# A change to a kernel

A Trainium2 kernel in raw Bass. Each change is traced through the code before it is run; then its result is given, and at the end why.

## The inputs

From the reference program:

~~~python
D_MODEL = 2048
BATCH = 1
SEQ = 256
DEPTH = 2
N_MIXERS = 2
RMS_EPS = 1e-6
LN_EPS = 1e-5
CONV_WIDTH = 31
DA_HEADS = 8
DA_HEAD_DIM = D_MODEL // (2 * DA_HEADS)
DA_V_DIM = 2 * DA_HEAD_DIM
ROPE_THETA = 500000.0
ROT_DIM = DA_HEAD_DIM // 4
Q_BLOCK = 128
D_FF = 5504
FFN_CONV_WIDTH = 3
N_CONF = (DEPTH + 1) // 2
N_ATTN = DEPTH // 2
kernel_name = "hybrid_conformer_diffattn_convffn"
_drawn_inputs = setup_inputs
def setup_inputs(seed: int = 0) -> dict:
    key = jax.random.key(seed)
    ks = jax.random.split(key, 32)
    f32 = jnp.float32
    D, F = D_MODEL, D_FF
    def nrm(k, shape, scale):
        return jax.random.normal(k, shape, f32) * scale
    x = jax.random.normal(ks[0], (BATCH, SEQ, D), f32)
    positions = jnp.broadcast_to(jnp.arange(SEQ, dtype=jnp.int32)[None, :], (BATCH, SEQ))
    return {
        "x": x,
        "positions": positions,
        "norm_mix": 1.0 + nrm(ks[1], (DEPTH, D), 0.01),
        "norm_ffn": 1.0 + nrm(ks[2], (DEPTH, D), 0.01),
        "norm_final": 1.0 + nrm(ks[3], (D,), 0.01),
        "conv_w_in": nrm(ks[4], (N_CONF, D, 2 * D), D ** -0.5),
        "conv_b_in": nrm(ks[5], (N_CONF, 2 * D), 0.01),
        "conv_dw": nrm(ks[6], (N_CONF, CONV_WIDTH, D), CONV_WIDTH ** -0.5),
        "conv_dw_b": nrm(ks[7], (N_CONF, D), 0.01),
        "conv_ln_g": 1.0 + nrm(ks[8], (N_CONF, D), 0.01),
        "conv_ln_b": nrm(ks[9], (N_CONF, D), 0.01),
        "conv_w_out": nrm(ks[10], (N_CONF, D, D), D ** -0.5),
        "conv_b_out": nrm(ks[11], (N_CONF, D), 0.01),
        "attn_w_qkv": nrm(ks[12], (N_ATTN, D, 2 * DA_HEADS * DA_HEAD_DIM * 2 + DA_HEADS * DA_V_DIM), D ** -0.5),
        "attn_lq1": nrm(ks[13], (N_ATTN, DA_HEAD_DIM), 0.1),
        "attn_lk1": nrm(ks[14], (N_ATTN, DA_HEAD_DIM), 0.1),
        "attn_lq2": nrm(ks[15], (N_ATTN, DA_HEAD_DIM), 0.1),
        "attn_lk2": nrm(ks[16], (N_ATTN, DA_HEAD_DIM), 0.1),
        "attn_subln_g": 1.0 + nrm(ks[17], (N_ATTN, DA_V_DIM), 0.01),
        "attn_w_o": nrm(ks[18], (N_ATTN, DA_HEADS * DA_V_DIM, D), (DA_HEADS * DA_V_DIM) ** -0.5),
        "ffn_w_gate": nrm(ks[19], (DEPTH, D, F), D ** -0.5),
        "ffn_w_up": nrm(ks[20], (DEPTH, D, F), D ** -0.5),
        "ffn_dw": nrm(ks[21], (DEPTH, FFN_CONV_WIDTH, F), FFN_CONV_WIDTH ** -0.5),
        "ffn_dw_b": nrm(ks[22], (DEPTH, F), 0.01),
        "ffn_w_down": nrm(ks[23], (DEPTH, F, D), F ** -0.5),
    }
def setup_inputs(seed=0):
    import zlib
    import numpy as np
    out = dict(_drawn_inputs(seed))
    spreads = {}
    factors = {'norm_mix': 5.653,
     'norm_ffn': 6.009,
     'norm_final': 34.613,
     'conv_b_in': 5.719,
     'conv_ln_g': 5.95,
     'conv_ln_b': 5.543,
     'conv_b_out': 9.286,
     'attn_lq1': 64.0,
     'attn_lk1': 51.52,
     'attn_subln_g': 64.0,
     'ffn_dw_b': 8.0,
     'conv_dw_b': 6.0,
     'attn_lq2': 5.556,
     'attn_lk2': 6.058}
    for name, (base, spread) in spreads.items():
        noise = np.random.default_rng([zlib.crc32(name.encode()), seed]).standard_normal(out[name].shape)
        drawn = base * np.exp(spread * noise) if base else spread * noise
        out[name] = __import__('jax').numpy.asarray(drawn.astype(out[name].dtype))
    for name, factor in factors.items():
        out[name] = (out[name] * factor).astype(out[name].dtype)
    return out
~~~

## The kernel

This version passes the check below. Parts that the changes do not touch are left out, as marked.

~~~python
from contextlib import ExitStack
import numpy as np
import concourse.bass as bass
from concourse import mybir
P = 128
F32 = mybir.dt.float32
F32R = mybir.dt.float32r
I32 = mybir.dt.int32
ALU = mybir.AluOpType
ACT = mybir.ActivationFunctionType
AX = mybir.AxisListType
HEADS = 8
# ... lines 13 to 59 left out
class Steps:
# ... lines 61 to 68 left out
    def mark(self, instruction):
        instruction.then_inc(self.sem, 1)
        self.k += 1
        return self.k
    def value(self, k):
        return self.base + self.i * self.per + k
    def wait(self, k=None):
        self.engine.wait_ge(self.sem, self.value(self.k if k is None else k))
def trunk(nc, x_in, positions, norm_mix, norm_ffn, norm_final, conv_w_in, conv_b_in, conv_dw, conv_dw_b,
          conv_ln_g, conv_ln_b, conv_w_out, conv_b_out, attn_w_qkv, attn_lq1, attn_lk1, attn_lq2, attn_lk2,
          attn_subln_g, attn_w_o, ffn_w_gate, ffn_w_up, ffn_dw, ffn_dw_b, ffn_w_down, rope_rows, dft_rows, out):
    _, T, D = x_in.shape
    F = ffn_w_gate.shape[2]
    STACK = conv_dw.shape[0]
    TAPS = STACK // 3 - 1
    FTAPS = ffn_dw.shape[1]
    KD, KF, TB = D // P, F // P, T // P
# ... lines 86 to 88 left out
    SCALE = float(P) ** -0.5
    ROT = 32
    assert T == 256 and TB == 2 and KD == 16 and D == HEADS * 2 * P and F % P == 0 and KF % 2 == 1
    WIDE = 4 * P
    KB = BLOCK_TILES // 4
    CH = D // WIDE
    ND = (KF + KB - 1) // KB
    NB = {"conv_in": KD // KB, "conv_out": KD // KB, "down0": ND, "v": KD // KB, "wo": KD // KB, "down1": ND}
    B, C = {}, {}
    blocks = units = 0
    for name, nb, ncks in [("conv_in", 2 * CH * KD // KB, 2 * CH * TB), ("conv_out", CH * KD // KB, CH * TB), ("up0", 2 * KF, 2 * KF),
                           ("down0", CH * ND, CH * TB), ("qk", 2 * KD, 2 * KD), ("v", CH * KD // KB, CH * TB),
                           ("wo", CH * KD // KB, CH * TB), ("up1", 2 * KF, 2 * KF), ("down1", CH * ND, CH * TB)]:
# ... lines 102 to 110 left out
    SHORT = {B[name] + ND * c + ND - 1 for name in ("down0", "down1") for c in range(CH)}
    def depth(n):
        return KF - KB * (ND - 1) if n in SHORT else KB
# ... lines 114 to 118 left out
    for name, count in [("up0", 2 * KF), ("qk", 2 * KD), ("v", 0), ("up1", 2 * KF)]:
        CORR[name], n = n, n + count
    GATE = {"up0": 0, "up1": KF}
    BATCH = 1
    OPER, n = {}, 0
    for name, count in [("x", KD), ("norm", KD // BATCH), ("conv_out", KD), ("up0", KF), ("down0", KD), ("attn", KD),
                        ("wo", KD), ("up1", KF)]:
        OPER[name], n = n, n + count
    OPER["end"] = n
    STAT = {name: n for n, name in enumerate(["input", "conv_out", "down0", "wo", "down1"])}
    with ExitStack() as ctx:
        def sb(name, shape, dt=F32, stack=ctx):
            return stack.enter_context(nc.sbuf_tensor("sb_" + name, shape, dt))
# ... lines 132 to 154 left out
        scaled = sb("scaled", [P, 2, T])
# ... lines 156 to 159 left out
        par_f = sb("par_f", [P, 2, 4 * KF])
        subln = sb("subln", [P, 2])
        rope_c = sb("rope_c", [ROT, 2])
        cos_t = sb("cos_t", [ROT, T])
        sin_t = sb("sin_t", [ROT, T])
        lam_neg = sb("lam_neg", [P, 1])
        warm = sb("warm", [P, 2])
        const = sb("const", [P, 3])
# ... lines 168 to 171 left out
        conv_mem = ExitStack()
        conv_op = sb("conv_op", [P, KD, 2 * T], F32R, stack=conv_mem)
        conv_mem.close()
        conv_mem = ExitStack()
        glu_op = sb("glu_op", [P, TB, 2, WIDE], F32R, stack=conv_mem)
        prod_op = sb("prod_op", [P, TB, 2, 2, WIDE], F32R, stack=conv_mem)
        prod = sb("prod", [P, TB * 2, WIDE], stack=conv_mem)
        in_rows = sb("in_rows", [P, 2, 2, WIDE], stack=conv_mem)
        tap_rows = sb("tap_rows", [P, 2, D], stack=conv_mem)
        dft_hi = sb("dft_hi", [P, 6, P], F32R, stack=conv_mem)
        dft_lo = sb("dft_lo", [P, 6, P], F32R, stack=conv_mem)
        conv = sb("conv", [P, TB, D], stack=conv_mem)
        prev_op = sb("prev_op", [STACK, WIDE], F32R, stack=conv_mem)
        prev_dft = sb("prev_dft", [STACK, 2, P], F32R, stack=conv_mem)
        rows_c = sb("rows_c", [2 * KD + 2, P], stack=conv_mem)
# ... lines 187 to 193 stand in the diff
        lam_prod = sb("lam_prod", [P, 2, P], stack=start_mem)
        lam_sum = sb("lam_sum", [P, 8], stack=start_mem)
        lam_exp = sb("lam_exp", [P, 8], stack=start_mem)
        rows_d = sb("rows_d", [2 * KD, P], stack=start_mem)
# ... lines 198 to 210 left out
        rot = sb("rot", [ROT, 2, T], stack=attn_mem)
# ... lines 212 to 221 left out
        sin_r = sb("sin_r", [ROT, T], stack=attn_mem)
# ... lines 223 to 228 left out
        hidden = sb("hidden", [P, KF, 2 * T], F32R)
# ... lines 230 to 237 left out
        par_d_loaded, par_c_loaded, par_f_loaded, rope_loaded, lam_loaded, stored = map(
            sem, ["par_d_loaded", "par_c_loaded", "par_f_loaded", "rope_loaded", "lam_loaded", "stored"])
# ... lines 240 to 242 left out
        gate_ready, gate_acted = sem("gate_ready"), sem("gate_acted")
        value_ready, operand_hi, operand_ready = map(sem, ["value_ready", "operand_hi", "operand_ready"])
# ... lines 245 to 249 left out
        par_turned, par_kept = sem("par_turned"), sem("par_kept")
        x_turned, in_rows_loaded, dft_loaded, taps_loaded = map(
            sem, ["x_turned", "in_rows_loaded", "dft_loaded", "taps_loaded"])
        dft_high, dft_ready, taps_turned, taps_kept = map(sem, ["dft_high", "dft_ready", "taps_turned", "taps_kept"])
# ... lines 254 to 257 left out
        prod_ready, prod_high, prod_split, inverse_done, conv_kept = map(
            sem, ["prod_ready", "prod_high", "prod_split", "inverse_done", "conv_kept"])
# ... lines 260 to 265 left out
        angle_ready, angle_abs, angle_acted, lam_summed, lam_exped = map(
            sem, ["angle_ready", "angle_abs", "angle_acted", "lam_summed", "lam_exped"])
# ... lines 268 to 270 left out
        dve_step, pool_step = sem("dve_step"), sem("pool_step")
# ... lines 272 to 281 left out
        value_t = [t[:, :, :].rearrange("p a t -> p (a t)") for t in (summed, scaled)]
        block = ctx.enter_context(nc.Block())
        @block.sync
        def _(sp):
# ... lines 286 to 304 left out
            def up(base, layer):
                with sp.Fori(0, KF // 2) as i:
                    up_turn(i, base, layer)
                up_turn(KF // 2, base, layer, 1)
# ... lines 309 to 346 left out
            sp.dma_start(rope_c[:, :], rope_rows).then_inc(rope_loaded, 16)
            sp.dma_start(pos_i[:, :], positions[0:1, :].to_broadcast([ROT, T])).then_inc(rope_loaded, 16)
# ... lines 349 to 360 left out
            for layer in range(2):
                sp.dma_start(rows_f[layer * KF:(layer + 1) * KF, 0:FTAPS, :],
                             ffn_dw[layer].rearrange("k (c p) -> c k p", p=P)).then_inc(par_f_loaded, 16)
                sp.dma_start(rows_f[layer * KF:(layer + 1) * KF, FTAPS, :],
# ... lines 365 to 378 left out
            up(B["up0"], 0)
            wide("down0", down_r[0])
# ... lines 381 to 400 left out
        def _(pool):
# ... lines 402 to 406 left out
            nc.gpsimd.memset(mask[:, :, :], 0.0).then_inc(consts_ready, 1)
            pool.wait_ge(consts_ready, 4)
            for b in (0, 2):
                nc.gpsimd.affine_select(out=mask[:, b, :], in_=mask[:, b, :], compare_op=ALU.is_ge,
# ... lines 411 to 417 stand in the diff
            pool.wait_ge(rope_loaded, 32)
            own.mark(nc.gpsimd.tensor_copy(quot[:, :], pos_i[:, :]))
# ... lines 420 to 425 stand in the diff
                own.wait()
# ... lines 427 to 435 stand in the diff
            own.wait()
            nc.gpsimd.tensor_scalar(quot[:, :], ang[:, :], -1.0, None, ALU.mult).then_inc(angle_ready, 1)
            own.done()
        @block.scalar
        def _(act):
            act.dma_start(rows_d[:, :], norm_mix.rearrange("l (c p) -> (l c) p", p=P)).then_inc(par_d_loaded, 16)
            act.dma_start(stage[:, 0, WIDE:2 * WIDE], conv_w_in[0][P:2 * P, D:D + WIDE]).then_inc(tile_landed[1], 16)
            def warm_up(func, at=0):
                nc.scalar.activation(warm[:, at:at + 1], const[:, 0:1], func)
            def hi(i, n, h):
# ... lines 446 to 449 left out
                elif h == 0 or first < 2:
# ... lines 451 to 463 left out
            def operand(i, dst, src, scale, oper):
                nc.scalar.activation(dst, src, ACT.Copy, scale=scale).then_inc(operand_hi, 1)
# ... lines 466 to 471 left out
            def rms_root(n):
                act.wait_ge(sq_ready, n + 1)
                nc.scalar.activation(row_scale[:, n, :], sq_sum[:, n, :], ACT.Sqrt, bias=const[:, 0:1],
                                     scale=1.0 / D).then_inc(root_ready, 1)
# ... lines 476 to 509 left out
            def keep_conv(c, b, banks, at_bank=0):
# ... lines 511 to 513 left out
                nc.scalar.activation(conv[:, b, WIDE * c:WIDE * (c + 1)], banks[:, at_bank + b, :], ACT.Copy).then_inc(conv_kept, 1)
# ... lines 515 to 519 left out
            def keep_taps(n):
                act.wait_ge(taps_turned, n + 1)
                nc.scalar.activation(tap_rows[0:HALF, n % 2, WIDE * (n // 2):WIDE * (n // 2 + 1)],
                                     aux[0:HALF, n % BANKS, :], ACT.Copy).then_inc(taps_kept, 1)
            act.wait_ge(par_kept, 1)
# ... lines 525 to 534 left out
            for at in range(len(ORDER["conv_in"]) - 1):
# ... lines 536 to 557 left out
                    prod_hi(c - 1, j - 3)
                hi(0, (0, at + 2), 1)
                if at < 2:
                    x_hi(at + 2)
# ... lines 562 to 572 stand in the diff
            prod_hi(last, 0)
            keep_conv(last - 1, 1, acc)
            prod_hi(last, 1)
            keep_conv(last, 0, acc, TB)
            hi(0, (0, B["conv_out"] + 1), 0)
            warm_up(ACT.Sqrt)
            for b in range(TB):
                act.wait_ge(ln_ready, b + 1)
                nc.scalar.activation(ln_root[:, b:b + 1], ln_mean[:, b, 1:2], ACT.Sqrt,
                                     bias=const[:, 1:2]).then_inc(ln_rooted, 1)
            warm_up(ACT.Silu, 1)
            def norm_quarter(q):
                for k in range(4 * q, 4 * q + 4):
# ... lines 586 to 588 left out
                    nc.scalar.activation(corr[:, k % BANKS, :], aux[:, k % BANKS, 0:T], ACT.Silu,
                                         bias=par_c[:, KD + k:KD + k + 1], scale=par_c[:, k:k + 1]).then_inc(ln_silu, 1)
# ... lines 591 to 600 left out
            def project(name, gain, ahead=2, norm=None):
                n, ends = STAT[name], ENDS[name]
                for at in range(CH * NB[name]):
# ... lines 604 to 608 left out
                        squares(n, before, C[name])
                    if ahead <= at + 2 and m + 2 < BLOCKS:
                        hi(0, (0, m + 2), 0)
                    if before is not None and gain is not None:
# ... lines 613 to 618 stand in the diff
                    squares(n, CH - 1, C[name])
                    norm_hi(n, CH - 1, gain)
                    rms_root(n)
            def hidden_high(i, name, e):
                act.wait_ge(value_ready, GATE[name] + 2 * i + e + 1)
                operand(i, hidden[:, 2 * i + e, 0:T], acted[:, e, :], 1.0, 0)
            def up_turn(i, name, layer, first=None, pairs=2):
                for e in range(pairs):
# ... lines 627 to 632 left out
                    elif first is None:
# ... lines 634 to 636 left out
                    act.wait_ge(gate_ready, GATE[name] + 2 * i + e + 1)
                    nc.scalar.activation(acted[:, e, :], scaled[:, e, :], ACT.Silu,
                                         bias=par_f[:, layer, bass.ds(FTAPS * KF + f, 1)]).then_inc(gate_acted, 1)
                    copy_corr(i, B[name], 2 * e + 1, C[name] + 2 * e + 1, 0)
                    hi(i, (4, n + 3), 1)
            def up(name, layer, before):
                up_turn(0, name, layer, before)
                warm_up(ACT.Silu)
                with act.Fori(1, KF // 2) as i:
                    up_turn(i, name, layer)
                up_turn(KF // 2, name, layer, pairs=1)
                hidden_high(KF // 2, name, 0)
            project("conv_out", 2, norm=norm_quarter)
            up("up0", 0, "conv_out")
            project("down0", 1)
            def exps(i):
                for e in range(2):
                    for b in range(TB):
                        if e == 0 and b == 0:
                            act.wait_ge(biased, i)
                        lo, up_ = (0, P) if b == 0 else (P, 3 * P)
                        nc.scalar.activation(expo[:, e, lo:up_], score[:, e, lo:up_], ACT.Exp,
                                             bias=biases[:, 2 * e + b:2 * e + b + 1], scale=SCALE,
# ... lines 660 to 676 left out
            def root_of(i, e):
                act.wait_ge(o_stat, 2 * i + e + 1)
                nc.scalar.activation(o_rms[:, e, :], aux[:, 3 - 3 * e, 0:T], ACT.Sqrt, bias=const[:, 0:1],
                                     scale=1.0 / (2 * P)).then_inc(o_root, 1)
# ... lines 681 to 688 left out
            def v_turn(i, first):
                for j in range(4):
# ... lines 691 to 696 left out
                    elif first and j == 3:
                        keep_probs(HEADS)
                    elif j == 0 and not first:
                        squares_of(i - 1, 0)
                        squares_of(i - 1, 1)
                    elif j == 1 and not first:
                        root_of(i - 1, 0)
                        root_of(i - 1, 1)
                    elif j == 2 and not first:
# ... lines 706 to 723 left out
            for b in range(TB):
# ... lines 725 to 729 left out
                nc.scalar.activation(row_scale[:, n, b:b + 1], sq_sum[:, n, b:b + 1], ACT.Sqrt, bias=const[:, 0:1],
                                     scale=1.0 / D).then_inc(root_ready, 1)
                if b == 0:
# ... lines 733 to 735 left out
                    nc.scalar.activation(rows, rows, ACT.Copy, scale=row_scale[:, n, 0:1]).then_inc(row_scaled[0], 1)
                else:
                    act.wait_ge(rms_ready, len(STAT) + 1)
                    rows = resid[:, 1, D - 2 * WIDE:D - WIDE]
                    nc.scalar.activation(rows, rows, ACT.Copy, scale=row_scale[:, n, 1:2]).then_inc(third_scaled, 1)
        @block.vector
        def _(dve):
            own = Steps(dve, dve_step)
            def lo(i, n, h):
                per, first = n
                size, off = columns(first)[h], h * columns(first)[0]
                dve.wait_ge(hi_ready, 2 * per * i + 2 * first + h + 1)
                slot = (2 * first + h) % PIECES
                nc.vector.tensor_tensor(w_lo[:, slot, 0:size], stage[:, first % STAGES, off:off + size],
                                        w_hi[:, slot, 0:size].bitcast(F32), ALU.subtract).then_inc(lo_ready, 1)
            def chunk_sum(dst, i, chunk_n, corr_n):
                dve.wait_ge(corr_ready, 4 * i + corr_n + 1)
                nc.vector.tensor_tensor(dst, acc[:, chunk_n % BANKS, 0:T], corr[:, chunk_n % BANKS, :],
                                        ALU.add).then_inc(evacuated, 1)
                dve.wait_ge(evacuated, 4 * i + chunk_n + 1 + BANKS)
            def low_part(dst, src, scale, count):
                dve.wait_ge(operand_hi, count)
                nc.vector.scalar_tensor_tensor(out=dst[:, T:2 * T], in0=src, scalar=scale,
                                               in1=dst[:, 0:T].bitcast(F32), op0=ALU.mult,
                                               op1=ALU.subtract).then_inc(operand_ready, 1)
            def row_squares(n):
                dve.wait_ge(squared, TB * CH * (n + 1))
                nc.vector.tensor_reduce(sq_sum[:, n, :], sq_parts[:, n, :, :], AX.X, ALU.add).then_inc(sq_ready, 1)
            def row_scales(n, last=False):
# ... lines 765 to 767 left out
                if not last:
                    for b in range(TB):
                        nc.vector.tensor_scalar(diag_row[:, b, :], ident[:, :], row_scale[:, n, b:b + 1], None,
                                                ALU.mult).then_inc(diag_row_ready, 1)
            def rms(n):
                dve.wait_ge(stat_ready, n)
                own.mark(nc.vector.tensor_copy(rms_t[:, :], aux[:, 3, T:2 * T]))
# ... lines 775 to 777 left out
            nc.vector.memset(const[:, 0:1], RMS_EPS).then_inc(const_ready, 1)
            nc.vector.memset(const[:, 1:2], LN_EPS).then_inc(const_ready, 1)
            nc.vector.memset(const[:, 2:3], float(np.pi / 2)).then_inc(const_ready, 1)
            def keep(n, dst, src):
                dve.wait_ge(par_turned, n + 1)
                nc.vector.tensor_copy(dst, src).then_inc(par_kept, 1)
            dve.wait_ge(consts_ready, CONSTS)
            keep(0, par_d[:, 0:2 * KD], acc[:, 0, 0:2 * KD])
            dve.wait_ge(par_kept, 1)
# ... lines 787 to 797 left out
            def keep_gate(c):
                dve.wait_ge(in_rows_loaded, 16 * 2 * (c + 1))
                dve.wait_ge(pieces_done, 2 * (8 * c + 4))
                for b in range(TB):
                    nc.vector.scalar_tensor_tensor(out=gate_t[b], in0=acc[:, b, :], scalar=row_scale[:, 0, b:b + 1],
                                                   in1=in_rows[:, c % 2, 0, :], op0=ALU.mult,
                                                   op1=ALU.add).then_inc(evacuated, 1)
            def glu(c):
                for b in range(TB):
# ... lines 807 to 810 left out
                    nc.vector.scalar_tensor_tensor(out=value_t[b], in0=acc[:, TB + b, :], scalar=row_scale[:, 0, b:b + 1],
                                                   in1=in_rows[:, c % 2, 1, :], op0=ALU.mult,
                                                   op1=ALU.add).then_inc(evacuated, 1)
# ... lines 814 to 817 left out
                    nc.vector.tensor_tensor(value_t[b], value_t[b], gate_t[b], ALU.mult).then_inc(glu_ready, 1)
# ... lines 819 to 827 left out
            def multiply(c, b):
                for m in range(2):
# ... lines 830 to 832 left out
                    nc.vector.tensor_tensor(prod[0:HALF, 2 * b + m, :], aux[0:HALF, 2 * b + m, :],
                                            tap_rows[0:HALF, m, WIDE * c:WIDE * (c + 1)],
                                            ALU.mult).then_inc(prod_ready, 1)
# ... lines 836 to 841 left out
            def keep_params():
# ... lines 843 to 845 left out
                for k in range(FTAPS + 1):
                    ins = nc.vector.tensor_copy(par_f[:, :, k * KF:(k + 1) * KF],
                                                aux[:, 0, k * 2 * KF:(k + 1) * 2 * KF
                                                    ].rearrange("p (l f) -> p l f", l=2))
                ins.then_inc(par_kept, 1)
                dve.wait_ge(par_kept, 3)
                own.mark(nc.vector.tensor_scalar(subln[:, :], par_c[:, 2 * KD:2 * KD + 2], 1.0 - LAMBDA_INIT, None,
                                                 ALU.mult))
            def measure_conv(c, b):
# ... lines 855 to 857 left out
                else:
                    dve.wait_ge(conv_kept, TB * c + b + 1)
# ... lines 860 to 875 left out
            lo(0, (0, 0), 1)
            x_lo(0, [2, 3])
            x_lo(1)
            lo(0, (0, 1), 0)
            lo(0, (0, 1), 1)
            for at in range(len(ORDER["conv_in"]) - 1):
                c, j = divmod(at, 8)
                lo(0, (0, at + 2), 0)
# ... lines 884 to 890 left out
                    glu(c - 1)
                if c > 0 and j in (3, 4):
                    multiply(c - 1, j - 3)
                    prod_lo(c - 1, j - 3)
# ... lines 895 to 903 stand in the diff
                    nc.vector.memset(prod[:, :, :], 0.0).then_inc(prod_cleared, 1)
                if at == 7:
                    dve.wait_ge(dft_high, 2)
                    nc.vector.tensor_tensor(dft_lo[:, 0:4, :], dft_in[:, 0:4, :], dft_hi[:, 0:4, :].bitcast(F32),
                                            ALU.subtract).then_inc(dft_ready, 1)
                    nc.vector.tensor_tensor(prev_dft[64:STACK, :, :], dft_in[64:STACK, 4:6, :],
                                            prev_dft[64:STACK, :, :].bitcast(F32), ALU.subtract).then_inc(dft_ready, 1)
                if at == 6:
                    dve.wait_ge(lam_loaded, 64)
                    own.mark(nc.vector.tensor_tensor(lam_prod[:, :, :], lam_rows[:, 0:2, :], lam_rows[:, 2:4, :], ALU.mult))
                    own.wait()
                    nc.vector.tensor_reduce(lam_sum[:, 0:2], lam_prod[:, :, :], AX.X, ALU.add).then_inc(lam_summed, 1)
                if at == 7:
                    dve.wait_ge(lam_exped, 1)
# ... lines 918 to 926 stand in the diff
                multiply(last, b)
                prod_lo(last, b)
            for b in range(TB):
                measure_conv(last - 1, b)
# ... lines 931 to 936 left out
            for b in range(TB):
                dve.wait_ge(ln_rooted, b + 1)
                own.mark(nc.vector.reciprocal(ln_root[:, b:b + 1], ln_root[:, b:b + 1]))
            for q, first, count in ((0, 0, 2), (0, 2, 2), *((q, 4 * q, 4) for q in range(1, CH))):
                for b in range(TB):
                    if first == 0:
                        own.wait(b + 1)
                    elif q == CH - 1:
                        dve.wait_ge(conv_kept, TB * last + b + 1)
                    cols = conv[:, b, P * first:P * (first + count)]
                    nc.vector.tensor_scalar(cols, cols, ln_mean[:, b, 0:1], ln_root[:, b:b + 1], ALU.subtract,
                                            ALU.mult).then_inc(ln_scaled, 1)
                if q == 1:
                    for k in range(2):
                        norm_split(k)
                    lo(0, (0, B["conv_out"] + 1), 0)
                if q == 2:
                    for k in range(2, 4):
                        norm_split(k)
                    lo(0, (0, B["conv_out"] + 1), 1)
# ... lines 957 to 960 left out
            def add_bias(c):
                dve.wait_ge(bias_loaded, 16)
                for b in range(TB):
                    ins = nc.vector.tensor_tensor(resid[:, b, WIDE * c:WIDE * (c + 1)],
                                                  resid[:, b, WIDE * c:WIDE * (c + 1)],
                                                  bias_rows[:, WIDE * c:WIDE * (c + 1)], ALU.add)
                    own.mark(ins)
            def evict(name, c, at):
                dve.wait_ge(pieces_done, 2 * (B[name] + at + 1))
                for b in range(TB):
                    cols = resid[:, b, WIDE * c:WIDE * (c + 1)]
                    unit = C[name] + TB * c + b
                    nc.vector.tensor_tensor(cols, acc[:, unit % BANKS, :], cols, ALU.add).then_inc(evacuated, 1)
# ... lines 974 to 978 left out
            def regain(c):
                dve.wait_ge(gain_loaded, 16)
                dve.wait_ge(squared, TB * (CH * STAT["down1"] + c + 1))
                for b in range(TB):
                    cols = resid[:, b, WIDE * c:WIDE * (c + 1)]
                    nc.vector.tensor_tensor(cols, cols, gain_rows[:, WIDE * c:WIDE * (c + 1)],
                                            ALU.mult).then_inc(gained, 1)
            def project(name, gain, bias=False, ahead=2, norm=None):
                ends = ENDS[name]
                if bias:
                    own.turn(0, TB * CH)
                for at in range(CH * NB[name]):
# ... lines 991 to 994 left out
                    if ahead <= at + 2 and m + 2 < BLOCKS:
                        lo(0, (0, m + 2), 0)
                    if before is not None and gain is not None:
                        norm_low(name, before, gain)
                    if at in ends and (gain is not None or ends[at] < CH - 1):
# ... lines 1000 to 1005 stand in the diff
                        add_bias(at)
                        if at == CH - 1:
                            own.wait()
# ... lines 1009 to 1015 left out
            def up_turn(i, name, layer, first=None, pairs=2):
                for e in range(pairs):
                    n = B[name] + 2 * e
                    f = 2 * i + e
                    lo(i, (4, n + 2), 0)
                    dve.wait_ge(corr_ready, 4 * i + CORR[name] + 2 * e + 1)
                    nc.vector.tensor_tensor(summed[:, 0, :], acc[:, (C[name] + 2 * e) % BANKS, 0:T],
                                            corr[:, (C[name] + 2 * e) % BANKS, :], ALU.add).then_inc(evacuated, 1)
                    lo(i, (4, n + 2), 1)
# ... lines 1025 to 1028 left out
                    elif first is None:
                        hidden_low(i - 1, name, 1)
                    dve.wait_ge(evacuated, 4 * i + C[name] + 2 * e + 1 + BANKS)
                    own.mark(nc.vector.tensor_tensor(gate_in[:, e, FPAD:FPAD + T], summed[:, 0, :], rms_t[:, :],
                                                     ALU.mult))
                    own.wait()
                    for k in range(FTAPS):
                        x = gate_in[:, e, k:k + T]
                        w = par_f[:, layer, bass.ds(k * KF + f, 1)]
                        if k == 0:
                            own.mark(nc.vector.tensor_scalar(scaled[:, e, :], x, w, None, ALU.mult))
                            own.wait()
                        else:
                            ins = nc.vector.scalar_tensor_tensor(out=scaled[:, e, :], in0=x, scalar=w,
                                                                 in1=scaled[:, e, :], op0=ALU.mult, op1=ALU.add)
                            if k < FTAPS - 1:
                                own.mark(ins)
# ... lines 1046 to 1048 left out
                    lo(i, (4, n + 3), 0)
                    dve.wait_ge(corr_ready, 4 * i + CORR[name] + 2 * e + 2)
                    nc.vector.tensor_tensor(summed[:, 1, :], acc[:, (C[name] + 2 * e + 1) % BANKS, 0:T],
                                            corr[:, (C[name] + 2 * e + 1) % BANKS, :],
                                            ALU.add).then_inc(evacuated, 1)
                    lo(i, (4, n + 3), 1)
                    dve.wait_ge(evacuated, 4 * i + C[name] + 2 * e + 2 + BANKS)
                    own.mark(nc.vector.tensor_tensor(summed[:, 1, :], summed[:, 1, :], rms_t[:, :], ALU.mult))
                    dve.wait_ge(gate_acted, GATE[name] + 2 * i + e + 1)
                    own.wait()
                    nc.vector.tensor_tensor(acted[:, e, :], acted[:, e, :], summed[:, 1, :],
                                            ALU.mult).then_inc(value_ready, 1)
            def up(name, layer, before):
# ... lines 1062 to 1065 left out
                with dve.Fori(1, KF // 2) as i:
                    own.turn(i - 1, 2 * steps)
                    up_turn(i, name, layer)
                own.done(KF // 2 - 1)
                own.turn(0, steps)
                up_turn(KF // 2, name, layer, pairs=1)
                own.done()
                hidden_low(KF // 2, name, 0)
            project("conv_out", 2, True, norm=norm_quarter)
            up("up0", 0, "conv_out")
            project("down0", 1)
            def tables():
                own.mark(nc.vector.tensor_copy(table[:, :], rms_t[:, :]))
                own.wait()
                dve.wait_ge(angle_acted, 2)
                own.mark(nc.vector.tensor_tensor(table[0:ROT, :], cos_t[:, :], rms_t[0:ROT, :], ALU.mult))
                own.mark(nc.vector.tensor_tensor(sin_r[:, :], sin_t[:, :], rms_t[0:ROT, :], ALU.mult))
                own.wait()
            swap = [(r + ROT // 2) % ROT for r in range(ROT)]
            def maxima(i):
                dve.wait_ge(scored, i)
                for e in range(2):
                    own.mark(nc.vector.tensor_tensor(score[:, e, :], aux[:, e, 0:3 * P],
                                                     mask[:, :, :].rearrange("p b k -> p (b k)"), ALU.add))
                masked = own.k
                for e in range(2):
                    own.wait(masked - 1 + e)
                    for b, (lo_, up_) in enumerate(((0, P), (P, 3 * P))):
                        own.mark(nc.vector.reduce_max(maxes[:, 2 * e + b:2 * e + b + 1], score[:, e, lo_:up_], AX.X))
                own.wait()
                nc.vector.tensor_scalar(biases[:, :], maxes[:, :], -SCALE, None, ALU.mult).then_inc(biased, 1)
            def combine(i):
                dve.wait_ge(exped, 4 * i)
                own.mark(nc.vector.reciprocal(recips[:, :], sums[:, :]))
                own.wait()
                own.mark(nc.vector.tensor_scalar(lam_rec[:, :], recips[:, 2:4], lam_neg[:, 0:1], None, ALU.mult))
                own.wait()
                for b, (lo_, up_) in enumerate(((0, P), (P, 3 * P))):
                    own.mark(nc.vector.tensor_scalar(negl[:, lo_:up_], expo[:, 1, lo_:up_], lam_rec[:, b:b + 1], None,
                                                     ALU.mult))
                scaled_2 = own.k
                for b, (lo_, up_) in enumerate(((0, P), (P, 3 * P))):
                    own.wait(scaled_2 - 1 + b)
                    ins = nc.vector.scalar_tensor_tensor(out=probs[:, lo_:up_], in0=expo[:, 0, lo_:up_],
                                                         scalar=recips[:, b:b + 1], in1=negl[:, lo_:up_],
                                                         op0=ALU.mult, op1=ALU.add)
                ins.then_inc(prob_ready, 1)
            def qk_turn(i, before):
                for j in range(4):
                    lo(i, (4, B["qk"] + j + 2), 0)
                    chunk_sum(summed[:, j % 2, :], i, C["qk"] + j, CORR["qk"] + j)
                    lo(i, (4, B["qk"] + j + 2), 1)
                    if j == 0 and before:
                        maxima(i)
                    elif j == 0:
                        rms(STAT["down0"])
                        tables()
                    s = summed[:, j % 2, :]
                    own.mark(nc.vector.tensor_tensor(qk_t[:, j, :], s, table[:, :], ALU.mult))
                    own.mark(nc.vector.stream_shuffle(rot[:, 0, :], s[0:ROT, :], swap))
                    own.wait()
                    own.mark(nc.vector.tensor_tensor(rot[:, 1, :], rot[:, 0, :], sin_r[:, :], ALU.mult))
                    own.wait()
                    nc.vector.tensor_tensor(qk_t[0:ROT, j, :], qk_t[0:ROT, j, :], rot[:, 1, :],
                                            ALU.add).then_inc(qk_ready, 1)
# ... lines 1131 to 1140 left out
            def keep_v(i):
                dve.wait_ge(pieces_done, 2 * (B["v"] + 4 * i + 3) + 2)
                for b in range(TB):
                    nc.vector.tensor_scalar(v_tok[:, i % 2, b, :], acc[:, (C["v"] + 2 * i + b) % BANKS, :],
                                            row_scale[:, STAT["down0"], b:b + 1], None, ALU.mult).then_inc(evacuated, 1)
            def o_sums(i, e):
                dve.wait_ge(o_squared, 2 * i + e + 1)
                nc.vector.tensor_tensor(o_sum[:, e, :], o_sq[:, e, 0:T], o_sq[:, e, T:2 * T],
                                        ALU.add).then_inc(o_summed, 1)
# ... lines 1150 to 1206 left out
            def last_rows(b):
                if b == 0:
                    dve.wait_ge(rows_done, 2)
                else:
                    dve.wait_ge(pieces_done, 2 * (B["down1"] + CH * ND))
                cols = resid[:, b, D - WIDE:D]
                unit = C["down1"] + TB * (CH - 1) + b
                nc.vector.tensor_tensor(cols, acc[:, unit % BANKS, :], cols, ALU.add).then_inc(evacuated, 1)
            def last_scale(b):
                dve.wait_ge(squared, TB * (CH * n + CH - 1) + b + 1)
                nc.vector.tensor_reduce(sq_sum[:, n, b:b + 1], sq_parts[:, n, b, :], AX.X, ALU.add).then_inc(sq_ready, 1)
                dve.wait_ge(root_ready, n + b + 1)
                nc.vector.reciprocal(row_scale[:, n, b:b + 1], row_scale[:, n, b:b + 1]).then_inc(rms_ready, 1)
            def last_tail(b):
                dve.wait_ge(rms_ready, n + b + 1)
                cols = resid[:, b, D - WIDE:D]
                nc.vector.scalar_tensor_tensor(out=cols, in0=cols, scalar=row_scale[:, n, b:b + 1],
                                               in1=gain_rows[:, D - WIDE:D], op0=ALU.mult,
                                               op1=ALU.mult).then_inc(tail_scaled[b], 1)
# ... lines 1226 to 1233 left out
            nc.vector.tensor_scalar(rows, rows, row_scale[:, n, 1:2], None, ALU.mult).then_inc(row_scaled[1], 1)
            last_tail(1)
        @block.tensor
        def _(pe):
# ... lines 1238 to 1356 left out
            def turn_taps(n):
                if n == 0:
                    pe.wait_ge(taps_ready, 2)
                    pe.wait_ge(operand_ready, OPER["x"] + KD)
                if n >= BANKS:
                    pe.wait_ge(taps_kept, n + 1 - BANKS)
                nc.tensor.matmul(aux[0:HALF, n % BANKS, :], kern_op[:, n % 2, 0:HALF],
# ... lines 1364 to 1370 stand in the diff
                pe.wait_ge(par_f_loaded, 16 * 4)
                for k in range(FTAPS + 1):
                    ins = turn_rows(0, k * 2 * KF, rows_f[:, k, :], 2 * KF)
                ins.then_inc(par_turned, 1)
            def triple(out, stationary, moving, begin, end):
                (s_hi, s_lo), (m_hi, m_lo) = stationary, moving
                nc.tensor.matmul(out, s_hi, m_hi, start=begin, stop=False)
                nc.tensor.matmul(out, s_hi, m_lo, start=False, stop=False)
                return nc.tensor.matmul(out, s_lo, m_hi, start=False, stop=end)
# ... lines 1380 to 1388 stand in the diff
                        pe.wait_ge(prev_high, 2 * c + 2)
                        pe.wait_ge(prev_split, c + 1)
                    for m in range(2):
                        if b:
# ... lines 1393 to 1407 left out
            pe.wait_ge(par_kept, 1)
# ... lines 1409 to 1411 left out
                if at < X_PARTS - 1 and k == 2:
                    turn_x(at + 1)
            for at in range(len(ORDER["conv_in"])):
                c, j = divmod(at, 8)
# ... lines 1416 to 1422 stand in the diff
                elif 0 < c < CH - 1 and j == 5:
                    halfway = lambda: inverse(c - 1, aux)
                if at == len(ORDER["conv_in"]) - 1:
                    rows_first("conv_in", at, [at], normed, KD)
# ... lines 1427 to 1447 left out
            def next_norm(at, k):
                if at == 1 and k == 0:
                    pe.wait_ge(conv_kept, TB * CH)
                if at % 2 == 1 and at < 2 * CH - 1 and k == 1:
                    turn_norm(at // 2 + 1)
            pe.wait_ge(conv_kept, TB * CH - 1)
            turn_norm(0)
            project("conv_out", conv_op, KD, [(k, OPER["norm"] + k + 1) for k in range(KD)], next_norm)
            def up(name, before):
# ... lines 1457 to 1461 left out
                with pe.Fori(1, KF // 2) as i:
                    for j in range(4):
                        block_mm(i, 4, B[name] + j, C[name] + j, normed)
                for j in range(2):
                    block_mm(KF // 2, 4, B[name] + j, C[name] + j, normed)
            def down(name, hidden_name, turn=True):
                base = OPER[hidden_name]
                project(name, hidden, KF, [(0, base + KF - 3), (KF - 3, base + KF - 2), (KF - 2, base + KF - 1),
                                           (KF - 1, base + KF)], turn=turn)
            up("up0", "conv_out")
            down("down0", "up0")
# ... lines 1473 to 1484 left out
            def qk_turn(i, before):
                for j in range(4):
                    halfway = {1: lambda: scores(i), 3: lambda: turn_probs(i)}.get(j) if before else None
                    arrivals = ()
                    if j == 0 and not before:
                        halfway = lambda: turn_resid("down0", CH - 1)
                        arrivals = [(0, OPER["attn"] - 4)] + [(KD - 4 + f, OPER["attn"] - 3 + f) for f in range(4)]
                    elif j == 1 and not before:
                        halfway = lambda: stat(STAT["down0"])
# ... lines 1494 to 1529 left out
            def v_turn(i, first):
                for j in range(4):
# ... lines 1532 to 1539 left out
                    elif j == 1 and not first:
                        o_stats(i - 1, 0)
                        o_stats(i - 1, 1)
                    elif j == 2 and first:
# ... lines 1544 to 1548 left out
            def last_heads(at, k):
# ... lines 1550 to 1552 left out
                elif (at, k) == (1, 0):
                    o_stats(last, 0)
                elif (at, k) == (1, 1):
# ... lines 1556 to 1584 left out
~~~

## The check

Each version is built for the chip and then run in the instruction-level simulator with its race detector on. The run must end, and the outputs must be finite and agree with the reference within bounds. A version can fail by a data race, a semaphore race, a deadlock, NaN or inf, wrong values, a read of memory that it has not written, or a refusal by the build. The simulator fills memory that was never written with NaN and refuses most reads of bytes that still belong to an earlier tile.

## Change 1, to the kernel above

~~~diff
--- before.py
+++ after.py
@@ -187,7 +187,6 @@
         rows_n = sb("rows_n", [2 * KD, P], stack=conv_mem)
         rows_f = sb("rows_f", [2 * KF, FTAPS + 1, P], stack=conv_mem)
         pos_i = sb("pos_i", [ROT, T], I32, stack=conv_mem)
-        turns_2pi = sb("turns_2pi", [ROT, T], stack=conv_mem)
         conv_mem.close()
         start_mem = ExitStack()
         lam_rows = sb("lam_rows", [P, 4, P], stack=start_mem)
@@ -411,7 +410,7 @@
                                         fill=-3.0e38, base=0, pattern=[[-1, P]],
                                         channel_multiplier=1).then_inc(consts_ready, 1)
             own = Steps(pool, pool_step)
-            ang, quot = sin_t, cos_t
+            ang, quot, turns_2pi = sin_t, cos_t, scaled[0:ROT, 0, :]
             MAGIC = 1.5 * 2.0 ** 23
             PIECE_COUNT, SCALES = 5, (18, 9, 0)
             own.turn(0, 2 + len(SCALES) * (2 + 2 * PIECE_COUNT) + 1)
@@ -420,6 +419,8 @@
             own.wait()
             own.mark(nc.gpsimd.tensor_scalar(ang[:, :], quot[:, :], rope_c[:, 0:1], None, ALU.mult))
             own.wait()
+            pool.wait_ge(gate_acted, GATE["up0"] + KF)
+            pool.wait_ge(value_ready, GATE["up0"] + KF)
             for s in SCALES:
                 own.mark(nc.gpsimd.tensor_scalar(quot[:, :], ang[:, :], float(2.0 ** -s / (2 * np.pi)), MAGIC,
                                                  ALU.mult, ALU.add))
@@ -427,9 +428,9 @@
                 own.mark(nc.gpsimd.tensor_scalar(quot[:, :], quot[:, :], MAGIC, None, ALU.subtract))
                 own.wait()
                 for c in two_pi_pieces(s, PIECE_COUNT):
-                    own.mark(nc.gpsimd.tensor_scalar(turns_2pi[:, :], quot[:, :], -c, None, ALU.mult))
+                    own.mark(nc.gpsimd.tensor_scalar(turns_2pi, quot[:, :], -c, None, ALU.mult))
                     own.wait()
-                    own.mark(nc.gpsimd.tensor_tensor(ang[:, :], ang[:, :], turns_2pi[:, :], ALU.add))
+                    own.mark(nc.gpsimd.tensor_tensor(ang[:, :], ang[:, :], turns_2pi, ALU.add))
                     own.wait()
             own.mark(nc.gpsimd.tensor_scalar(ang[:, :], ang[:, :], float(np.float32(3.1415925)),
                                              float(np.float32(-3.1415925)), ALU.min, ALU.max))
@@ -562,11 +563,6 @@
                 if at == 6:
                     act.wait_ge(lam_summed, 1)
                     nc.scalar.activation(lam_exp[:, 0:2], lam_sum[:, 0:2], ACT.Exp).then_inc(lam_exped, 1)
-                if at == 15:
-                    act.wait_ge(angle_abs, 1)
-                    nc.scalar.activation(cos_t[:, :], cos_t[:, :], ACT.Sin, bias=const[0:ROT, 2:3],
-                                         scale=-1.0).then_inc(angle_acted, 1)
-                    nc.scalar.activation(sin_t[:, :], sin_t[:, :], ACT.Sin, scale=rope_c[:, 1:2]).then_inc(angle_acted, 1)
             last = CH - 1
             glu_hi(last)
             keep_conv(last - 1, 0, acc)
@@ -613,6 +609,12 @@
                         norm_hi(n, before, gain)
                     if ahead <= at + 2 and m + 2 < BLOCKS:
                         hi(0, (0, m + 2), 1)
+                    if name == "down0" and at == 2 * ND:
+                        act.wait_ge(angle_abs, 1)
+                        nc.scalar.activation(cos_t[:, :], cos_t[:, :], ACT.Sin, bias=const[0:ROT, 2:3],
+                                             scale=-1.0).then_inc(angle_acted, 1)
+                        nc.scalar.activation(sin_t[:, :], sin_t[:, :], ACT.Sin,
+                                             scale=rope_c[:, 1:2]).then_inc(angle_acted, 1)
                     if at == CH * NB[name] - 2:
                         warm_up(ACT.Sqrt)
                 if gain is not None:
@@ -895,9 +897,9 @@
                 if 0 < c < CH - 1 and j == 6:
                     for b in range(TB):
                         measure_conv(c - 1, b)
-                if at == 8:
+                lo(0, (0, at + 2), 1)
+                if at == 15:
                     keep_params()
-                lo(0, (0, at + 2), 1)
                 if at < 2:
                     x_lo(at + 2)
                 if at == 5:
@@ -918,9 +920,6 @@
                     own.mark(nc.vector.tensor_tensor(lam_neg[:, :], lam_exp[:, 1:2], lam_exp[:, 0:1], ALU.subtract))
                     own.wait()
                     own.mark(nc.vector.tensor_scalar(lam_neg[:, :], lam_neg[:, :], LAMBDA_INIT, None, ALU.subtract))
-                if at == 14:
-                    dve.wait_ge(angle_ready, 1)
-                    nc.vector.tensor_tensor(cos_t[:, :], cos_t[:, :], sin_t[:, :], ALU.max).then_inc(angle_abs, 1)
             last = CH - 1
             glu(last)
             for b in range(TB):
@@ -1000,6 +999,9 @@
                         evict(name, ends[at], at)
                     if ahead <= at + 2 and m + 2 < BLOCKS:
                         lo(0, (0, m + 2), 1)
+                    if name == "down0" and at == 2 * ND - 2:
+                        dve.wait_ge(angle_ready, 1)
+                        nc.vector.tensor_tensor(cos_t[:, :], cos_t[:, :], sin_t[:, :], ALU.max).then_inc(angle_abs, 1)
                     if gain is None and at - 2 in ends:
                         regain(ends[at - 2])
                     if bias and at < CH:
@@ -1364,7 +1366,7 @@
                                  taps_op[:, WIDE * (n // 2):WIDE * (n // 2 + 1)], start=True, stop=True
                                  ).then_inc(taps_turned, 1)
             def turn_params():
-                pe.wait_ge(taps_kept, 2 * CH)
+                pe.wait_ge(conv_kept, TB)
                 pe.wait_ge(par_c_loaded, 16 * 4)
                 turn_rows(1, 2 * T - 2 * KD, rows_n[:, :], 2 * KD)
                 turn_rows(1, 0, rows_c[:, :], 2 * KD + 2).then_inc(par_turned, 1)
@@ -1380,9 +1382,10 @@
             def forward(c, rows=range(TB)):
                 if c == 0:
                     pe.wait_ge(dft_ready, 2)
-                    pe.wait_ge(par_kept, 3)
+                    pe.wait_ge(taps_kept, 2 * CH)
                 elif c < CH - 1:
                     pe.wait_ge(conv_kept, TB * c)
+                    pe.wait_ge(par_kept, 3)
                 for b in rows:
                     pe.wait_ge(glu_split, TB * c + b + 1)
                     if b:
@@ -1416,7 +1419,7 @@
                 halfway = None
                 if at in TAP_TURNS:
                     halfway = lambda: [turn_taps(n) for n in TAP_TURNS[at]]
-                elif at == 9:
+                elif at == 15:
                     halfway = turn_params
                 elif c > 0 and j == 2:
                     halfway = lambda: forward(c - 1)
~~~

### Trace

1. The diff, hunk by hunk.
- Allocation: `turns_2pi` ([32, 256] fp32, 1024 bytes) leaves `conv_mem`.
- Pool: `turns_2pi` becomes `scaled[0:ROT, 0, :]`. Waits for `gate_acted` and `value_ready` at 43 are added before the range reduction. Both uses drop the extra subscript.
- ACT: the two Sin activations leave conv_in turn 15 and enter `project("down0")` at turn `2 * ND`.
- DVE: `keep_params` moves from turn 8 to turn 15, behind `lo`. The `angle_ready` wait and max move from conv_in turn 14 to down0 turn `2 * ND - 2`.
- PE: `turn_params` moves from turn 9 to turn 15 and waits for `conv_kept` TB. `forward(0)` waits for `taps_kept` 2·CH, and the middle chunks wait for `par_kept` 3.

2. Are the new operands legal? `scaled` is SBUF fp32 [128, 2, 256], so the slice is [32, 256] from partition 0. `quot`, `ang` and the slice all start there. No PSUM is involved, so Pool may use it. `own.turn(...)` still counts the same marks, since only waits were added. Legal.

3. Who else uses `scaled` around the Pool work? It is `value_t[1]` in conv_in, and in `up_turn` DVE writes `scaled[:, e, :]` while ACT reads it for Silu. D_FF = 5504 gives KF = 43. Turn 0 contributes 2 increments, turns 1..20 contribute 40, and turn 21 with `pairs=1` contributes 1, for a total of 43. The last `gate_acted` increment rides on the last read of `scaled` in up0, and `value_ready` 43 follows it. The front side is closed by `pool.wait_ge(gate_acted, GATE["up0"] + KF)`.

4. Can up1 overwrite the slice while Pool still uses it? Pool's last use is followed by `own.wait()`, the clamp, another `own.wait()` and the `angle_ready` increment. DVE waits for that increment in down0, before its own up1 writes. Back side ordered. Each semaphore is raised at one printed place by one engine, and up1's increments come after this chain, so they cannot meet Pool's wait for 43.

5. Can the moved waits form a cycle? Pool needs up0 complete. DVE asks for `angle_ready` at down0 turn 2·ND−2, and ACT asks for `angle_abs` two turns later. Nothing printed in up0 waits for Pool, whose program ends at `own.done()`. `tables()` still waits for `angle_acted` 2 in attention. No cycle shows.

6. The parameter move. The forward(0) turn (at = 10) used to be covered by `par_kept` 3, which implied the tap copies out of `aux`; the direct `taps_kept` 8 replaces that. At turn 15 `turn_rows` writes `aux` banks 1 and 0. The inverse for chunk 0 ran at turn 13 (c = 1, j = 5), and `conv_kept` 2 says ACT has copied both its rows out. The products that fed the inverse came from DVE's reads of `aux`, so those reads are behind as well. The next writer, forward(1) at turn 18, waits for `par_kept` 3. DVE's `lo` for turn 17 now precedes `keep_params`, so the PE is not starved by it. The bodies of `inverse` and `keep_params` are partly unprinted, but the printed waits are coherent.

7. Which orderings left with the removed blocks? Earlier, DVE waited for `angle_ready` at conv_in turn 14 and ACT for `angle_abs` at turn 15. Everything Pool had done, including its read of `pos_i`, therefore preceded the rest of the program on both engines. That now happens only in down0. `pos_i` sits in `conv_mem`, so the question is who reuses its bytes between conv_in and down0.

8. Offsets in the second `conv_mem`, bytes per partition: glu_op 8192 → 8192; prod_op 16384 → 24576; prod 8192 → 32768; in_rows 8192 → 40960; tap_rows 16384 → 57344; dft_hi and dft_lo 6144 → 63488; conv 16384 → 79872; prev_op 2048 → 81920; prev_dft 1024 → 82944; rows_c 512 → 83456; rows_n 512 → 83968; rows_f 2048 → 86016; pos_i 1024 → 87040. The removed tensor ended at 88064. `conv_mem.close()` gives the region back.

9. `hidden` is [128, 43, 512] in F32R, 43 · 2048 = 88064 bytes, exactly the old size of the region. The close of `attn_mem` before it lies in left-out lines, so its base is not printed. The nested stacks and equal sizes strongly indicate the same base. Then `hidden[:, 42, 0:T]` occupies bytes 86016..87040, which are exactly those of `pos_i`.

10. The writer there: `hidden_high(KF // 2, name, 0)` with i = 21 gives index 42. It runs `act.wait_ge(value_ready, 43)` and then `operand(i, hidden[:, 42, 0:T], acted[:, 0, :], 1.0, 0)` on ACT. The reader is Pool's `tensor_copy(quot[:, :], pos_i[:, :])`, marked only on `pool_step`. Does any wait connect them? `consts_ready` is raised before the read. `pool_step` is shown only in Pool's own waits. `angle_ready` is first awaited in down0, after this write. `value_ready` comes from DVE, which has not heard from Pool about the copy. Pool's new waits order Pool behind DVE, which is the wrong direction. No edge is left.

11. The DMA that fills `pos_i` raises `rope_loaded`, whose only printed waiter is Pool. The engines run independent streams and synchronize only through semaphores, as the Trainium skill states in "Trainium Architecture — The Big Picture". The copy occurring early in time is not an order. Values would likely be right, since Pool reads long before up0 ends, but the race detector looks at the missing edge. `rows_c`, `rows_n` and `rows_f` are still covered through `par_turned` and `par_kept`.

12. Weighing: the `scaled` alias, the Sin move and the parameter move close on printed waits. The lost transitive order on `pos_i` does not, given the overlay by `hidden`. The unprinted base of `hidden` is the main doubt. The forecast is a data race between Pool's read of `pos_i` and ACT's write of `hidden` tile 42 at the end of up0.

Verdict before the run: it fails with a data race (chance of passing: 21 in 100).

### Result

The version failed with a data race.

~~~text
RaceCondition: Single-core race (core 0)
WRITE(sb_hidden) without proper synchronization with prior op READ(sb_pos_i) which is Pool instruction #12, but this WRITE is only synchronized with Pool instructions through #11.
Prior Instruction I-596 :  PL TensorCopy wait:S[rope_loaded]>=32 out=[dt.float32@sb_cos_t_set:[[256, 32], [1, 256]]] in=[dt.int32@sb_pos_i_set:[[256, 32], [1, 256]]]  update:S[pool_step]++1
Current Instruction I-1419 : ACT Activation wait:S[value_ready]>=43 out=[dt.float32r@sb_hidden_set+21504:[[22016, 128], [1, 256]]] in=[dt.float32@sb_acted_set:[[512, 128], [1, 256]], 0, 1, 0] func=ActivationFunctionType.Copy  update:S[operand_hi]++1
~~~

## Trying a fix

Steps 9 and 10 found this fault: `sb_hidden_set+21504` is tile 42 (42 · 512), and Pool #12 is the `pos_i` copy, whose `pool_step` increment ACT never awaits. A repair must give ACT that edge before `up0`; `pool_step` 1 supplies it without spending bytes.

~~~diff
--- before.py
+++ after.py
@@ -650,4 +650,5 @@
                 hidden_high(KF // 2, name, 0)
             project("conv_out", 2, norm=norm_quarter)
+            act.wait_ge(pool_step, 1)
             up("up0", 0, "conv_out")
             project("down0", 1)
~~~

The copy is Pool's first mark, so count 1 on `pool_step` covers it and, through Pool's wait on `rope_loaded`, the load. Pool waits for its own count before the next mark, so later increments follow the counted one. The copy comes before Pool's new gate waits, so no cycle arises. The remaining risk is a second fault behind this one, in the unprinted parts of the parameter move or in the late Sin; the printed waits there look complete. Chance of passing: 85 in 100.

The patched version passed the check.

The pass confirms that `act.wait_ge(pool_step, 1)` orders the copy before the `hidden` write; the patched version was not run on a chip. The patch cures the fault and holds ACT's entry into `up0` until that copy. "must give ACT that edge before `up0`" is too strict: tile 42 is written after the loop, so a wait just before `hidden_high(KF // 2, name, 0)` would also do.

## Why change 1 failed

Engines run independent streams and synchronize only through semaphores, as the Trainium skill states in "Trainium Architecture — The Big Picture". Before the change, `dve.wait_ge(angle_ready, 1)` at conv_in turn 14 carried Pool's read into every later DVE increment, `value_ready` included.

The change moved that wait to `down0`, after the write of tile 42, so the chip lacks the order as well, although the copy is likely to run far earlier. No run shown here produced a corrupted value.

The trace in hindsight. The forecast was right. Steps 7 to 10 decided it, and they hold; the recount gives 2 + 40 + 1 = 43 and 42 · 2048 = 86016. Step 9 inferred the base of `hidden`, which left-out lines hide, from the nested stacks and equal sizes; the message, naming both tensors and offset 21504, settles that tile 42 and `pos_i` share bytes. Step 6 rested partly on the unprinted lines of `inverse` and `keep_params`; the patched version's pass shows no objection there under the check, nor to the `scaled` alias. The load of `pos_i` is not named by the message; the patch orders it too, because Pool's copy waits for `rope_loaded` 32.

To carry over. When a cross-engine wait is moved later, list every earlier access that it ordered, on the signalling engine and transitively on those that it had waited for, and check whether a conflicting access to the same bytes, also through another tensor laid over them, now comes before the wait's new place with no other wait to order it.
